# A change to a kernel

A Trainium2 kernel in Tile. Each change is traced through the code before it is run; then its result is given, and at the end why.

## The inputs

From the reference program:

~~~python
D_MODEL = 1024
BATCH = 1
SEQ = 256
DEPTH = 1
N_MIXERS = 2
N_META = 16
POOL_WINDOWS = (2, 4, 8, 16)
POOL_GROUPS = len(POOL_WINDOWS)
POOL_GROUP_DIM = D_MODEL // POOL_GROUPS
MAX_WIN = max(POOL_WINDOWS)
HEAD_DIM = 64
N_HEADS = D_MODEL // HEAD_DIM
ATTN_BLOCK = 128
NEG_INF = -1e30
N_EXPERTS = 32
TOP_K = 4
D_EXPERT = D_MODEL
SWIGLU_LIMIT = 7.0
SWIGLU_ALPHA = 1.702
EXPERT_ROW_BLOCK = 256
DEEPNORM_ALPHA = (2 * DEPTH) ** 0.25
DEEPNORM_BETA = (8 * DEPTH) ** -0.25
LN_EPS = 1e-5
N_POOL_LAYERS = (DEPTH + N_MIXERS - 1) // N_MIXERS
N_FOX_LAYERS = DEPTH // N_MIXERS
kernel_name = 'hybrid_pool_fox_moe_deepnorm'
_drawn_inputs = setup_inputs
def setup_inputs(seed: int = 0) -> dict:
    key = jax.random.key(seed)
    ks = jax.random.split(key, 15)
    d, e, f, h = D_MODEL, N_EXPERTS, D_EXPERT, N_HEADS
    nrm = jax.random.normal
    x = nrm(ks[0], (BATCH, SEQ, d), jnp.float32)
    meta_tokens = nrm(ks[1], (N_META, d), jnp.float32)
    pool_w = nrm(ks[2], (N_POOL_LAYERS, POOL_GROUPS, POOL_GROUP_DIM, POOL_GROUP_DIM), jnp.float32) * (POOL_GROUP_DIM ** -0.5 * DEEPNORM_BETA)
    pool_scale = 1.0 + 0.02 * nrm(ks[3], (N_POOL_LAYERS, d), jnp.float32)
    col_scale = jnp.concatenate([jnp.ones((2 * d,), jnp.float32),
                                 jnp.full((d,), DEEPNORM_BETA, jnp.float32),
                                 jnp.ones((h,), jnp.float32)])
    attn_w_in = nrm(ks[4], (N_FOX_LAYERS, d, 3 * d + h), jnp.float32) * (d ** -0.5) * col_scale
    attn_b_f = jax.random.uniform(ks[5], (N_FOX_LAYERS, h), jnp.float32, minval=1.0, maxval=4.0)
    attn_w_out = nrm(ks[6], (N_FOX_LAYERS, d, d), jnp.float32) * (d ** -0.5 * DEEPNORM_BETA)
    ln_g = 1.0 + 0.02 * nrm(ks[7], (DEPTH, 2, d), jnp.float32)
    ln_b = 0.01 * nrm(ks[8], (DEPTH, 2, d), jnp.float32)
    router_w = nrm(ks[9], (DEPTH, d, e), jnp.float32) * (d ** -0.5)
    router_b = 0.01 * nrm(ks[10], (DEPTH, e), jnp.float32)
    w1 = nrm(ks[11], (DEPTH, e, d, 2 * f), jnp.float32) * (d ** -0.5)
    b1 = 0.01 * nrm(ks[12], (DEPTH, e, 2 * f), jnp.float32)
    w2 = nrm(ks[13], (DEPTH, e, f, d), jnp.float32) * (f ** -0.5 * DEEPNORM_BETA)
    b2 = 0.01 * nrm(ks[14], (DEPTH, e, d), jnp.float32)
    return {'x': x, 'meta_tokens': meta_tokens, 'pool_w': pool_w, 'pool_scale': pool_scale,
            'attn_w_in': attn_w_in, 'attn_b_f': attn_b_f, 'attn_w_out': attn_w_out,
            'ln_g': ln_g, 'ln_b': ln_b, 'router_w': router_w, 'router_b': router_b,
            'w1': w1, 'b1': b1, 'w2': w2, 'b2': b2}
def setup_inputs(seed=0):
    import zlib
    import numpy as np
    out = dict(_drawn_inputs(seed))
    spreads = {}
    factors = {'meta_tokens': 2.838,
     'pool_scale': 3.574,
     'router_b': 3.761,
     'b1': 8.0,
     'b2': 8.0,
     'ln_b': 2.736}
    for name, (base, spread) in spreads.items():
        noise = np.random.default_rng([zlib.crc32(name.encode()), seed]).standard_normal(out[name].shape)
        drawn = base * np.exp(spread * noise) if base else spread * noise
        out[name] = __import__('jax').numpy.asarray(drawn.astype(out[name].dtype))
    for name, factor in factors.items():
        out[name] = (out[name] * factor).astype(out[name].dtype)
    return out
~~~

## The kernel

This version passes the check below.

~~~python
from contextlib import ExitStack
import concourse.bass as bass
import concourse.tile as tile
from concourse import mybir
from concourse.bass import ds
from concourse.masks import make_identity
from concourse._compat import with_exitstack
F32 = mybir.dt.float32
BF16 = mybir.dt.bfloat16
I32 = mybir.dt.int32
U32 = mybir.dt.uint32
AF = mybir.ActivationFunctionType
ALU = mybir.AluOpType
AX = mybir.AxisListType
P = 128
D = 1024
SEQ = 256
NT = SEQ // P
N_META = 16
WINDOWS = (2, 4, 8, 16)
G = len(WINDOWS)
GD = D // G
E = 32
K = 4
CAP = 64
KC = D // P
LIMIT = 7.0
SWIGLU_ALPHA = 1.702
DN_ALPHA = 2.0 ** 0.25
EPS = 1e-5
W_BUFS = 4
WARM = 4
REST = 8
LEN = N_META + SEQ
AUX = 5 * KC + E + KC * E
@with_exitstack
def moe_trunk(ctx: ExitStack, tc: tile.TileContext, x, pool_w, aux_in, b1_in, w1, w2, w2_last, b2, out):
    nc = tc.nc
    const = ctx.enter_context(tc.tile_pool(name="const", bufs=1))
    small = ctx.enter_context(tc.tile_pool(name="small", bufs=2))
    mid = ctx.enter_context(tc.tile_pool(name="mid", bufs=2))
    wpool = ctx.enter_context(tc.tile_pool(name="wpool", bufs=W_BUFS))
    psum = ctx.enter_context(tc.tile_pool(name="psum", bufs=1, space=bass.MemoryType.PSUM))
    def bank(tag, bufs):
        return psum.tile([P, 512], F32, tag=tag, name=f"ps_{tag}", bufs=bufs)
    def bank_h():
        return bank("h", 2)
    turns = [0, 0]
    def bank_t(i=None):
        if i is None:
            i = turns[0] = 1 - turns[0]
        return bank(f"t{i}", 1)
    def bank_y():
        return bank("y", 1)
    def bank_o(i=None):
        if i is None:
            i = turns[1] = (turns[1] + 1) % 3
        return bank(f"o{i}", 1)
    ident = const.tile([P, P], F32, name="ident")
    make_identity(nc, ident)
    slots = const.tile([P, CAP], F32, name="slots")
    eids = const.tile([P, E], F32, name="eids")
    ones_f = const.tile([P, P], F32, name="ones_f")
    nc.vector.memset(ones_f, 1.0)
    eps_in = const.tile([P, 1], F32, name="eps_in")
    nc.vector.memset(eps_in, EPS / DN_ALPHA ** 2)
    eps_out = const.tile([P, 1], F32, name="eps_out")
    nc.vector.memset(eps_out, EPS)
    root = const.tile([P, 1], F32, name="root")
    ones_b = const.tile([P, P], BF16, name="ones_b")
    nc.vector.memset(ones_b, 1.0)
    before = const.tile([P, P], BF16, name="before")
    h = const.tile([P, NT, D], F32, name="h")
    b2r = const.tile([E + 1, D], F32, name="b2r")
    aux = const.tile([P, AUX], F32, name="aux")
    b1 = const.tile([P, 2 * KC * E], F32, name="b1")
    psT, g0T, b0T, g1T, b1nT = (aux[:, i * KC:(i + 1) * KC] for i in range(5))
    rb = aux[:, 5 * KC:5 * KC + E]
    rw = aux[:, 5 * KC + E:].rearrange("p (k e) -> p k e", e=E)
    b1T = b1.rearrange("p (c e u) -> p c e u", c=KC, u=2)
    gates = const.tile([P, NT, E], F32, name="gates")
    place = const.tile([P, NT, E], F32, name="place")
    over = const.tile([1, 1], I32, name="over")
    def spread(row, i, p):
        for k in range(4):
            spread.last = nc.tensor.matmul(p[:, k * P:(k + 1) * P], rhs=ident, start=True, stop=True,
                                           lhsT=row[:, 4 * i + k:4 * i + k + 1].to_broadcast([P, P]))
        return p
    def columns():
        return [mid.tile([P, KC // 2, 2 * CAP], F32, tag=f"xg{i}", name=f"xg{i}") for i in range(2)]
    def stats(st, z, i):
        nc.vector.bn_stats(st[:, i, :], z[i])
    def moments(z, mv, st=None):
        if st is None:
            st = small.tile([P, 2, 6], F32, name="ln_st")
            for i in range(2):
                stats(st, z, i)
        nc.vector.bn_aggr(mv, st)
    def rstd(mv, eps):
        v = small.tile([P, NT], F32, name="ln_v")
        y = small.tile([P, NT], F32, name="ln_y")
        a = small.tile([P, NT], F32, name="ln_a")
        rstd.root = nc.scalar.activation(a, mv[:, :, 1], AF.Sqrt, bias=eps)
        nc.vector.tensor_scalar(v, mv[:, :, 1], eps, -0.5, op0=ALU.add, op1=ALU.mult)
        nc.vector.reciprocal(y, a)
        nc.vector.tensor_mul(a, y, y)
        nc.vector.tensor_mul(a, a, v)
        nc.vector.scalar_tensor_tensor(y, a, 1.5, y, op0=ALU.add, op1=ALU.mult)
        return y
    def halves(t):
        return [t[:, i:i + 512] for i in range(0, D, 512)]
    def dispatch(places, d):
        for t in range(NT):
            nc.vector.tensor_tensor(d[:, t], slots.unsqueeze(1).to_broadcast([P, 2, CAP]),
                                    places[:, t].unsqueeze(2).to_broadcast([P, 2, CAP]), op=ALU.is_equal)
    def gather(d, xg, banks):
        n = KC // len(banks)
        for b, bank_b in enumerate(banks):
            p = bank_b()
            for k in range(b * n, (b + 1) * n):
                for t in range(NT):
                    nc.tensor.matmul(p[:, (k % n) * P:(k % n + 1) * P], lhsT=h[:, t, k * P:(k + 1) * P],
                                     rhs=d[:, t].rearrange("p i s -> p (i s)"), start=(t == 0), stop=(t == NT - 1))
            for k in range(b * n, (b + 1) * n):
                pk = p[:, (k % n) * P:(k % n + 1) * P]
                if k < 4:
                    gx = nc.scalar.activation(xg[0][:, k, :], pk, AF.Identity, scale=g0T[:, k:k + 1],
                                              bias=b0T[:, k:k + 1])
                else:
                    nc.vector.tensor_scalar(xg[1][:, k - 4, :], pk, g0T[:, k:k + 1], b0T[:, k:k + 1],
                                            op0=ALU.mult, op1=ALU.add)
        return gx
    g1_b = const.tile([P, D], F32, name="g1_b")
    b1_b = const.tile([P, D], F32, name="b1_b")
    xg0 = columns()
    d0 = mid.tile([P, NT, 2, CAP], F32, tag="disp", name="d0")
    with tc.tile_pool(name="pro", bufs=1) as pro:
        xT = pro.tile([P, KC, LEN], F32, name="xT")
        zT = xT[:, :, N_META:]
        pw = pro.tile([P, G, 2, GD], F32, name="pw")
        xv = x.rearrange("p (k s) -> p k s", k=KC)
        pv = pool_w.rearrange("p (g c d) -> p g c d", g=G, c=2)
        nc.sync.dma_start(out=aux, in_=aux_in)
        for i in (1, 0):
            nc.sync.dma_start(out=xT[:, 4 * i:4 * i + 4], in_=xv[:, 4 * i:4 * i + 4])
            nc.sync.dma_start(out=pw[:, 2 * i:2 * i + 2], in_=pv[:, 2 * i:2 * i + 2])
        nc.sync.dma_start(out=b1, in_=b1_in)
        nc.scalar.dma_start(out=b2r, in_=b2)
        diff = pro.tile([P, P], F32, name="diff")
        nc.gpsimd.iota(diff, pattern=[[1, P]], base=0, channel_multiplier=-1, allow_small_or_imprecise_dtypes=True)
        nc.gpsimd.iota(slots, pattern=[[1, CAP]], base=0, channel_multiplier=0, allow_small_or_imprecise_dtypes=True)
        nc.gpsimd.iota(eids, pattern=[[1, E]], base=0, channel_multiplier=0, allow_small_or_imprecise_dtypes=True)
        nc.vector.tensor_scalar(before, diff, 0.0, None, op0=ALU.is_gt)
        def warm(n, p):
            for _ in range(n):
                w = nc.tensor.matmul(p, lhsT=ones_f, rhs=ones_f.unsqueeze(1).to_broadcast([P, 4, P]),
                                     start=True, stop=True)
            return w
        w = warm(WARM, bank_t())
        nc.scalar.activation(root, eps_in, AF.Sqrt)
        rg = pro.tile([P, KC, 2 * E], F32, name="rg")
        minus = pro.tile([P, P], F32, name="minus")
        nc.vector.memset(minus, -1.0)
        nc.vector.tensor_tensor(rg[:, :, :E], rw, g0T.unsqueeze(2).to_broadcast([P, KC, E]), op=ALU.mult)
        nc.vector.tensor_tensor(rg[:, :, E:], rw, b0T.unsqueeze(2).to_broadcast([P, KC, E]), op=ALU.mult)
        pc = bank_y()
        with tc.issue_after(w.ins):
            for k in range(KC):
                w = nc.tensor.matmul(pc[:, :2 * E], lhsT=minus, rhs=rg[:, k, :], start=(k == 0), stop=(k == KC - 1))
        with tc.issue_after(w.ins):
            warm(2, bank_t())
        cg = pro.tile([P, 2 * E], F32, name="cg")
        nc.scalar.copy(cg, pc[:, :2 * E])
        psc = pro.tile([P, KC], F32, name="psc")
        for g, wd in enumerate(WINDOWS):
            nc.scalar.mul(psc[:, 2 * g:2 * g + 2], psT[:, 2 * g:2 * g + 2], 1.0 / (wd * DN_ALPHA))
        uT = pro.tile([P, G, 2, SEQ], F32, name="uT")
        def pool(g):
            wd = WINDOWS[g]
            v = xT[:, 2 * g:2 * g + 2]
            n, s = 1, v
            while 2 * n < wd:
                s2 = pro.tile([P, 2, LEN], F32, tag=f"s{n % 3}", name="s2")
                nc.vector.tensor_tensor(s2[:, :, 2 * n - 1:], s[:, :, 2 * n - 1:], s[:, :, n - 1:LEN - n], op=ALU.add)
                s, n = s2, 2 * n
            o, lo = uT[:, g], N_META
            if wd == 2:
                nc.vector.tensor_tensor(o, v[:, :, lo - 1:LEN - 1], v[:, :, lo:], op=ALU.subtract)
            else:
                nc.vector.tensor_tensor(o, s[:, :, lo:], s[:, :, lo - n:LEN - n], op=ALU.add)
                nc.vector.scalar_tensor_tensor(o, v[:, :, lo:], -float(wd), o, op0=ALU.mult, op1=ALU.add)
        def mix(g, p):
            for c2 in range(2):
                for c in range(2):
                    nc.tensor.matmul(p[:, c2 * SEQ:(c2 + 1) * SEQ], lhsT=pw[:, g, c, c2 * P:(c2 + 1) * P],
                                     rhs=uT[:, g, c, :], start=(c == 0), stop=(c == 1))
        def sum_up(g, p):
            for c2 in range(2):
                k = 2 * g + c2
                nc.vector.scalar_tensor_tensor(zT[:, k], p[:, c2 * SEQ:(c2 + 1) * SEQ], psc[:, k:k + 1], zT[:, k],
                                               op0=ALU.mult, op1=ALU.add)
        pz = {g: b() for g, b in ((3, bank_h), (2, bank_h), (1, lambda: bank_o(2)), (0, bank_y))}
        for g in (3, 2, 1, 0):
            pool(g)
            mix(g, pz[g])
            if g == 1:
                sum_up(3, pz[3])
        for g in (2, 1, 0):
            sum_up(g, pz[g])
        nc.vector.tensor_sub(cg[:, E:], rb, cg[:, E:])
        zs = [[bank_t() for _ in range(NT)], [bank_o(t) for t in range(NT)]]
        mv = pro.tile([P, NT, 2], F32, name="mv")
        sts = [pro.tile([P, 2, 6], F32, name=f"st{t}") for t in range(NT)]
        def turn(i):
            for t in range(NT):
                for k in range(4):
                    nc.tensor.transpose(zs[i][t][:, k * P:(k + 1) * P], zT[:, 4 * i + k, t * P:(t + 1) * P], ident)
                nc.vector.bn_stats(sts[t][:, i, :], zs[i][t])
        turn(1)
        pls = [bank_h() for _ in range(NT)]
        for t in range(NT):
            for k in range(4, KC):
                nc.tensor.matmul(pls[t][:, :E], lhsT=zT[:, k, t * P:(t + 1) * P], rhs=rg[:, k, :E],
                                 start=(k == 4), stop=False)
        turn(0)
        for t in range(NT):
            for k in range(4):
                nc.tensor.matmul(pls[t][:, :E], lhsT=zT[:, k, t * P:(t + 1) * P], rhs=rg[:, k, :E],
                                 start=False, stop=(k == 3))
        for t in range(NT):
            nc.vector.bn_aggr(mv[:, t, :], sts[t])
        rs = rstd(mv, eps_in)
        nmr = pro.tile([P, NT], F32, name="nmr")
        nc.vector.scalar_tensor_tensor(nmr, mv[:, :, 0], -1.0, rs, op0=ALU.mult, op1=ALU.mult)
        logits = pro.tile([P, NT, E], F32, name="logits")
        top_v = pro.tile([P, NT, 8], F32, name="top_v")
        top_i = pro.tile([P, NT, 8], U32, name="top_i")
        top_f = pro.tile([P, NT, 8], F32, name="top_f")
        neg = pro.tile([P, NT], F32, name="neg")
        ex = pro.tile([P, NT, K], F32, name="ex")
        exs = pro.tile([P, NT], F32, name="exs")
        eq = pro.tile([P, NT, K, E], F32, name="eq")
        mask = pro.tile([P, NT, E], F32, name="mask")
        mask_b = pro.tile([P, NT, E], BF16, name="mask_b")
        for t in range(NT):
            nc.vector.scalar_tensor_tensor(logits[:, t, :], cg[:, :E], mv[:, t, 0:1], pls[t][:, :E],
                                           op0=ALU.mult, op1=ALU.add)
            nc.vector.scalar_tensor_tensor(logits[:, t, :], logits[:, t, :], rs[:, t:t + 1], cg[:, E:],
                                           op0=ALU.mult, op1=ALU.add)
        for i in range(2):
            for t in range(NT):
                nc.scalar.activation(h[:, t, i * 512:(i + 1) * 512], zs[i][t], AF.Identity,
                                     scale=rs[:, t:t + 1], bias=nmr[:, t:t + 1])
        def last_row(row, dst):
            for i in range(2):
                nc.scalar.copy(dst[:, i * 512:(i + 1) * 512], spread(row, i, bank_y()))
        last_row(g1T, g1_b)
        with tc.issue_after(spread.last.ins):
            warm(1, bank_o(2))
        for t in range(NT):
            nc.vector.max(top_v[:, t, :], logits[:, t, :])
            nc.vector.max_index(top_i[:, t, :], top_v[:, t, :], logits[:, t, :])
        nc.vector.tensor_copy(top_f, top_i)
        for t in range(NT):
            nc.vector.tensor_tensor(eq[:, t], eids.unsqueeze(1).to_broadcast([P, K, E]),
                                    top_f[:, t, :K].unsqueeze(2).to_broadcast([P, K, E]), op=ALU.is_equal)
            nc.vector.tensor_reduce(mask[:, t, :], eq[:, t].rearrange("p k e -> p e k"), axis=AX.X, op=ALU.add)
        nc.vector.tensor_copy(mask_b, mask)
        pp = bank_o(2)
        nc.tensor.matmul(pp[:, 0:E], lhsT=before, rhs=mask_b[:, 0, :], start=True, stop=True)
        nc.tensor.matmul(pp[:, E:2 * E], lhsT=before, rhs=mask_b[:, 1, :], start=True, stop=False)
        nc.tensor.matmul(pp[:, E:2 * E], lhsT=ones_b, rhs=mask_b[:, 0, :], start=False, stop=True)
        nc.tensor.matmul(pp[0:1, 2 * E:3 * E], lhsT=ones_b[:, 0:1], rhs=mask_b[:, 0, :], start=True, stop=False)
        nc.tensor.matmul(pp[0:1, 2 * E:3 * E], lhsT=ones_b[:, 0:1], rhs=mask_b[:, 1, :], start=False, stop=True)
        nc.vector.scalar_tensor_tensor(place, pp[:, :2 * E].rearrange("p (t e) -> p t e", t=NT), 1.0, mask,
                                       op0=ALU.add, op1=ALU.mult)
        nc.vector.tensor_scalar_add(place, place, -1.0)
        dispatch(place[:, :, 0:2], d0)
        gx = gather(d0, xg0, (bank_t, bank_t, bank_o, bank_o))
        nc.vector.tensor_scalar_mul(neg, top_v[:, :, 0], -1.0)
        with tc.issue_after(gx.ins):
            for t in range(NT):
                nc.scalar.activation(ex[:, t, :], top_v[:, t, :K], AF.Exp, bias=neg[:, t:t + 1],
                                     accum_out=exs[:, t:t + 1])
        nc.vector.reciprocal(exs, exs)
        for t in range(NT):
            nc.vector.tensor_scalar_mul(ex[:, t, :], ex[:, t, :], exs[:, t:t + 1])
            nc.vector.tensor_mul(eq[:, t], eq[:, t], ex[:, t, :].unsqueeze(2).to_broadcast([P, K, E]))
            nc.vector.tensor_reduce(gates[:, t, :], eq[:, t].rearrange("p k e -> p e k"), axis=AX.X, op=ALU.add)
        most = small.tile([1, 1], F32, name="most")
        nc.vector.tensor_reduce(most, pp[0:1, 2 * E:3 * E], axis=AX.X, op=ALU.max)
        nc.vector.tensor_copy(over, most)
    work = ctx.enter_context(tc.tile_pool(name="work", bufs=1))
    acc = work.tile([P, NT, D], F32, name="acc")
    def load_w1(src, pieces=((0, 4), (0, 4))):
        v = src.rearrange("(i p j) f -> i p j f", p=P, j=4)
        ts = []
        for i, js in enumerate(pieces):
            wt = wpool.tile([P, 4, 2 * D], F32, tag="w", name="w1t")
            for j, j2 in zip(js, js[1:]):
                nc.sync.dma_start(out=wt[:, j:j2], in_=v[i][:, j:j2])
            ts.append(wt)
        return lambda k: ts[k // 4][:, k % 4, :]
    def load_w2(src, js=(0, KC)):
        v = src.rearrange("(p j) f -> p j f", j=KC)
        wt = wpool.tile([P, KC, D], F32, tag="w", name="w2t")
        for j, j2 in zip(js, js[1:]):
            nc.sync.dma_start(out=wt[:, j:j2], in_=v[:, j:j2])
        return lambda k: wt[:, k, :].rearrange("p (c o s) -> p o c s", c=2, o=2)
    def load_w2_halves():
        ts = wpool.tile([P, 2, KC, 512], F32, tag="w", name="w2h")
        for c, pieces in enumerate(((0, 4, 8), (0, 4, 6, 8))):
            for k, k2 in zip(pieces, pieces[1:]):
                nc.sync.dma_start(out=ts[:, c, k:k2], in_=w2_last[c, :, k:k2])
        return [ts[:, c] for c in range(2)]
    def dispatched(places):
        d = mid.tile([P, NT, 2, CAP], F32, tag="disp", name="disp")
        dispatch(places, d)
        return d
    def slot_rows(d, gate):
        dg = work.tile([P, NT, 2, CAP], F32, tag="dg", name="dg", bufs=1)
        nc.vector.tensor_mul(dg, d, gate.unsqueeze(3).to_broadcast([P, NT, 2, CAP]))
        s = work.tile([P, 2, SEQ], F32, tag="srow", name="srow", bufs=2)
        p = bank_t()
        for t in range(NT):
            nc.tensor.transpose(p[:, t * P:(t + 1) * P], dg[:, t].rearrange("p i s -> p (i s)"), ident)
        nc.scalar.copy(s[:, 0], p[:, :SEQ])
        nc.scalar.copy(s[:CAP, 1], p[CAP:, :SEQ])
        nc.scalar.copy(s[CAP:, 1], p[:CAP, :SEQ])
        return s
    def mlp_in(xcols, w1k):
        ph = [bank_h() for _ in range(2)]
        for k in range(KC):
            wk = w1k(k)
            for u in range(2):
                for hf in range(2):
                    last[k // 4] = nc.tensor.matmul(ph[u][hf * CAP:(hf + 1) * CAP], lhsT=xcols(k),
                                                    rhs=wk[:, u * D + hf * 512:u * D + (hf + 1) * 512],
                                                    start=(k == 0), stop=(k == KC - 1))
        return ph
    def swiglu(ph, bias, banks=(bank_t, bank_t)):
        pre = []
        for u in range(2):
            hs = work.tile([P, 512], F32, tag="hs", name="hs", bufs=3)
            nc.scalar.copy(hs, ph[u])
            pt = banks[u]()
            for j in range(4):
                nc.tensor.transpose(pt[:, j * P:(j + 1) * P], hs[:, j * P:(j + 1) * P], ident)
            a = work.tile([P, KC, CAP], F32, tag=f"a{u}", name=f"a{u}", bufs=1)
            nc.vector.tensor_add(a, pt.rearrange("p (c s) -> p c s", s=CAP),
                                 bias[:, :, u].unsqueeze(2).to_broadcast([P, KC, CAP]))
            pre.append(a)
        gate, up = pre
        nc.vector.tensor_scalar_min(gate, gate, LIMIT)
        sig = work.tile([P, KC, CAP], F32, tag="sig", name="sig", bufs=1)
        nc.scalar.activation(sig, gate, AF.Sigmoid, scale=SWIGLU_ALPHA)
        nc.vector.tensor_scalar(up, up, LIMIT, -LIMIT, op0=ALU.min, op1=ALU.max)
        nc.vector.tensor_mul(gate, gate, sig)
        act = work.tile([P, KC, CAP], F32, tag="act", name="act", bufs=2)
        nc.vector.scalar_tensor_tensor(act.rearrange("p c s -> p (c s)"), up.rearrange("p c s -> p (c s)"), 1.0,
                                       gate.rearrange("p c s -> p (c s)"), op0=ALU.add, op1=ALU.mult)
        return act
    def rows_of(o, i):
        r = (o ^ i) * CAP
        return slice(r, r + CAP)
    def out_evac(py, y, cols, i):
        for o in range(2):
            r = rows_of(o, i)
            if o:
                nc.scalar.copy(y[r, o, cols], py[o])
            else:
                nc.vector.tensor_copy(y[r, o, cols], py[o])
    def mlp_out(act, w2k, y, i, to=bank_y):
        p = to()
        py = [p[rows_of(o, i)] for o in range(2)]
        for n in range(KC):
            hf, j = divmod(n, 4)
            wk = w2k(n)
            for o in range(2):
                nc.tensor.matmul(py[o], lhsT=act[:, 2 * j + hf, :], rhs=wk[:, o],
                                 start=(n == 0), stop=(n == KC - 1))
        out_evac(py, y, slice(0, 512), i)
    def mlp_out_half(py, act, wt, ks):
        for n in ks:
            hf, j = divmod(n, 4)
            for o in range(2):
                nc.tensor.matmul(py[o], lhsT=act[:, 2 * j + hf, :], rhs=wt[:, n, o * 256:(o + 1) * 256],
                                 start=(n == 0), stop=(n == KC - 1))
    def outputs():
        return work.tile([P, 2, 512], F32, tag="y", name="y", bufs=2)
    def combine(y, s, first=False):
        for t in range(NT):
            for o in range(2):
                p = bank_o()
                nc.tensor.matmul(p, lhsT=s[:, o, t * P:(t + 1) * P], rhs=y[:, o, :], start=True, stop=True)
                a = acc[:, t, :].rearrange("p (c o s) -> p o c s", c=2, o=2)[:, o]
                pv = p.rearrange("p (c s) -> p c s", c=2)
                if first:
                    nc.vector.tensor_copy(a, pv)
                else:
                    nc.vector.tensor_add(a, a, pv)
    def add_rest():
        for i in range(2):
            sl = slice(i * 512, (i + 1) * 512)
            p = spread(g0T, i, bank_o())
            for t in range(NT):
                r = work.tile([P, 512], F32, tag="hs", name="rest", bufs=3)
                nc.vector.tensor_mul(r, h[:, t, sl], p)
                nc.vector.scalar_tensor_tensor(acc[:, t, sl], r, DN_ALPHA, acc[:, t, sl], op0=ALU.mult, op1=ALU.add)
        p = bank_o()
        for t in range(NT):
            nc.tensor.transpose(p[:E, t * P:(t + 1) * P], gates[:, t, :], ident)
        gT = work.tile([E + 1, SEQ], F32, name="gT")
        nc.vector.memset(gT[E:E + 1, :], DN_ALPHA)
        nc.scalar.copy(gT[:E], p[:E, :SEQ])
        for t in range(NT):
            for i in range(2):
                p = bank_o()
                sl = slice(i * 512, (i + 1) * 512)
                nc.tensor.matmul(p, lhsT=gT[:, t * P:(t + 1) * P], rhs=b2r[:, sl], start=True, stop=True)
                nc.vector.tensor_add(acc[:, t, sl], acc[:, t, sl], p)
    def store(z, g, b, sts=(None, None)):
        mv, os = small.tile([P, NT, 2], F32, name="ln_mv"), []
        for t in range(NT):
            moments(z[t], mv[:, t, :], sts[t])
            os.append([o.rearrange("p k s -> p (k s)") for o in columns()])
        rs = rstd(mv, eps_out)
        for t in range(NT):
            for i in range(2):
                nc.vector.scalar_tensor_tensor(os[t][i], z[t][i], mv[:, t, 0:1], halves(g)[i],
                                               op0=ALU.subtract, op1=ALU.mult)
        for t in range(NT):
            for i in range(2):
                nc.vector.scalar_tensor_tensor(os[t][i], os[t][i], rs[:, t:t + 1], halves(b)[i],
                                               op0=ALU.mult, op1=ALU.add)
                nc.sync.dma_start(out=out[t * P:(t + 1) * P, i * 512:(i + 1) * 512], in_=os[t][i])
    def overflow():
        with tc.For_i(0, E, 1) as e:
            pe = work.tile([P, NT, 2], F32, tag="pe", name="pe", bufs=2)
            ge = work.tile([P, NT, 2], F32, tag="ge", name="ge", bufs=2)
            be = work.tile([P, KC, 1, 2], F32, tag="be", name="be", bufs=2)
            nc.vector.tensor_copy(pe[:, :, 0:1], place[:, :, ds(e, 1)])
            nc.vector.tensor_scalar_add(pe[:, :, 1:2], place[:, :, ds(e, 1)], -float(CAP))
            for i in range(2):
                nc.vector.tensor_copy(ge[:, :, i:i + 1], gates[:, :, ds(e, 1)])
            nc.vector.tensor_copy(be, b1T[:, :, ds(e, 1), :])
            w1k = load_w1(w1[ds(e, 1)].rearrange("e d f -> (e d) f"))
            w2k = load_w2(w2[ds(e, 1)].rearrange("e d f -> (e d) f"))
            for c in range(1, SEQ // CAP, 2):
                nc.vector.tensor_scalar_add(pe, pe, -float(CAP if c == 1 else 2 * CAP))
                d = dispatched(pe)
                xg = columns()
                gather(d, xg, (bank_o, bank_o))
                s = slot_rows(d, ge)
                y = outputs()
                for i in range(2):
                    ph = mlp_in(lambda k: xg[k // 4][:, k % 4, i * CAP:(i + 1) * CAP], w1k)
                    mlp_out(swiglu(ph, be[:, :, 0, :]), w2k, y, i)
                combine(y, s)
    pairs, acts, w2s, last = {}, {}, {}, [None, None]
    def prepare(pair):
        d = dispatched(place[:, :, 2 * pair:2 * pair + 2])
        s = slot_rows(d, gates[:, :, 2 * pair:2 * pair + 2])
        xg = columns()
        gather(d, xg, (bank_o, bank_o))
        pairs[pair] = s, outputs(), xg
    def finish(e, to=bank_y):
        pair, i = divmod(e, 2)
        mlp_out(acts[e], w2s[e], pairs[pair][1], i, to)
    pairs[0] = None, None, xg0
    z = []
    def onto(y, s, c, last=False):
        for t in range(NT):
            for o in range(2):
                nc.tensor.matmul(z[t][c][:, o * 256:(o + 1) * 256], lhsT=s[:, o, t * P:(t + 1) * P],
                                 rhs=y[:, o, c * 256:(c + 1) * 256], start=False, stop=last and o == 1,
                                 skip_group_check=True)
    for e in range(E):
        pair, i = divmod(e, 2)
        js = (0, 4) if e < E - 5 else (0, 2, 4)
        w1k = load_w1(w1[e], (js, js if e < E - 1 else (0, 2, 3, 4)))
        for x in range(max(e - 1, 0), e + (e == E - 3)):
            if e <= E - 3:
                w2s[x] = load_w2(w2[x], [2 * j for j in js])
        if i == 0:
            xg = pairs[pair][-1]
        ph = mlp_in(lambda k: xg[k // 4][:, k % 4, i * CAP:(i + 1) * CAP], w1k)
        if e == 0:
            with tc.issue_after(last[1].ins):
                pairs[0] = slot_rows(d0, gates[:, :, 0:2]), outputs(), xg0
        elif e <= E - 3:
            if i and pair:
                s, y, _ = pairs[pair - 1]
                with tc.issue_after(last[0].ins):
                    combine(y, s, pair == 1)
            finish(e - 1)
        acts[e] = swiglu(ph, b1T[:, :, e, :], (bank_t, bank_t) if e < E - 2 else (lambda: bank_t(0), bank_y))
        if e == E - 1:
            nc.scalar.activation(root, acts[e][:, 0, 0:1], AF.Sqrt, scale=0.0, bias=eps_out)
        if i and e + 1 < E:
            prepare(pair + 1)
        if e == REST:
            with tc.issue_after(last[1].ins):
                add_rest()
        if e == REST + 4:
            with tc.issue_after(last[1].ins):
                last_row(b1nT, b1_b)
        if e == E - 3:
            finish(e, lambda: bank_t(0))
            s, y, _ = pairs[pair]
            z += [[bank_o(), bank_o()], [bank_o(), bank_t(1)]]
            for t in range(NT):
                for c in range(2):
                    nc.tensor.matmul(z[t][c], lhsT=ident, rhs=acc[:, t, c * 512:(c + 1) * 512], start=True, stop=False,
                                     skip_group_check=True)
            for c in range(2):
                onto(y, s, c)
    s, y, _ = pairs[E // 2 - 1]
    mlp_out(acts[E - 2], load_w2(w2[E - 2], (0, 2, 4, 6, 8)), y, 0, bank_h)
    wts = load_w2_halves()
    sts = [small.tile([P, 2, 6], F32, name="ln_st") for _ in range(NT)]
    pys = []
    for c in range(2):
        p = (bank_h, bank_y)[c]()
        pys.append([p[rows_of(o, 1), :256] for o in range(2)])
    def close(c):
        out_evac(pys[c], y, slice(c * 256, (c + 1) * 256), 1)
        onto(y, s, c, True)
        for t in range(NT):
            stats(sts[t], z[t], c)
    mlp_out_half(pys[0], acts[E - 1], wts[0], range(KC))
    mlp_out_half(pys[1], acts[E - 1], wts[1], range(4))
    close(0)
    mlp_out_half(pys[1], acts[E - 1], wts[1], range(4, KC))
    close(1)
    store(z, g1_b, b1_b, sts)
    with tc.issue_after(rstd.root.ins):
        for t in range(NT):
            for c in range(2):
                nc.scalar.copy(acc[:, t, c * 512:(c + 1) * 512], z[t][c])
    n_over = nc.values_load(over[0:1, 0:1], min_val=0, max_val=SEQ)
    with tc.If(n_over > CAP):
        overflow()
        store([halves(acc[:, t, :]) for t in range(NT)], g1_b, b1_b)
def kernel(**inputs):
    import numpy as np
    import concourse.bacc as bacc
    from concourse.bass_utils import run_bass_kernel_spmd
    f = {n: np.asarray(a) for n, a in inputs.items()}
    pw = f["pool_w"].reshape(G, 2, P, GD).transpose(2, 0, 1, 3).reshape(P, -1)
    b1t = f["b1"].reshape(E, 2, 2, 4, P).transpose(4, 3, 2, 0, 1).reshape(P, -1)
    aux = [f["pool_scale"].reshape(KC, P).T, f["ln_g"].reshape(2, KC, P)[0].T, f["ln_b"].reshape(2, KC, P)[0].T,
           f["ln_g"].reshape(2, KC, P)[1].T, f["ln_b"].reshape(2, KC, P)[1].T,
           np.broadcast_to(f["router_b"].reshape(1, E), (P, E)),
           f["router_w"].reshape(KC, P, E).transpose(1, 0, 2).reshape(P, -1)]
    x = np.concatenate([f["meta_tokens"], f["x"].reshape(SEQ, D)])
    laid = {
        "x": x.T.reshape(KC, P, LEN).transpose(1, 0, 2).reshape(P, -1),
        "pool_w": pw,
        "aux": np.concatenate(aux, axis=1),
        "b1": b1t,
        "w1": f["w1"].reshape(E, KC // 4, 4, P, 2 * D).transpose(0, 1, 3, 2, 4).reshape(E, D, 2 * D),
        "w2": f["w2"].reshape(E, KC, P, D).transpose(0, 2, 1, 3).reshape(E, D, D),
        "w2_last": f["w2"].reshape(E, KC, P, 2, 512)[-1].transpose(2, 1, 0, 3),
        "b2": np.concatenate([f["b2"].reshape(E, D), f["ln_b"].reshape(2, D)[:1]]),
    }
    nc = bacc.Bacc("TRN2", target_bir_lowering=False, num_devices=1)
    arrays, args = {}, []
    for name, a in laid.items():
        a = np.ascontiguousarray(a)
        arrays[f"in_{name}"] = a
        args.append(nc.dram_tensor(f"in_{name}", a.shape, mybir.dt.from_np(a.dtype), kind="ExternalInput").ap())
    args.append(nc.dram_tensor("out", (SEQ, D), F32, kind="ExternalOutput").ap())
    with tile.TileContext(nc) as tc:
        moe_trunk(tc, *args)
    r = run_bass_kernel_spmd(nc, [arrays], core_ids=[0])
    return r.results[0]["out"].reshape(1, SEQ, D)
~~~

## The check

Each version is built for the chip and then run in the instruction-level simulator with its race detector on. The run must end, and the outputs must be finite and agree with the reference within bounds. A version can fail by a data race, a semaphore race, a deadlock, NaN or inf, wrong values, a read of memory that it has not written, or a refusal by the build. The simulator fills memory that was never written with NaN and refuses most reads of bytes that still belong to an earlier tile. Tile gives a tile its slot at its first write; tiles of one tag take their slots in the order in which the code first writes them, while other ready work may be reordered; a deadlock over slots is found when the kernel is built.

## Change 1, to the kernel above

~~~diff
--- before.py
+++ after.py
@@ -88,14 +88,6 @@
         return p
     def columns():
         return [mid.tile([P, KC // 2, 2 * CAP], F32, tag=f"xg{i}", name=f"xg{i}") for i in range(2)]
-    def stats(st, z, i):
-        nc.vector.bn_stats(st[:, i, :], z[i])
-    def moments(z, mv, st=None):
-        if st is None:
-            st = small.tile([P, 2, 6], F32, name="ln_st")
-            for i in range(2):
-                stats(st, z, i)
-        nc.vector.bn_aggr(mv, st)
     def rstd(mv, eps):
         v = small.tile([P, NT], F32, name="ln_v")
         y = small.tile([P, NT], F32, name="ln_y")
@@ -107,8 +99,6 @@
         nc.vector.tensor_mul(a, a, v)
         nc.vector.scalar_tensor_tensor(y, a, 1.5, y, op0=ALU.add, op1=ALU.mult)
         return y
-    def halves(t):
-        return [t[:, i:i + 512] for i in range(0, D, 512)]
     def dispatch(places, d):
         for t in range(NT):
             nc.vector.tensor_tensor(d[:, t], slots.unsqueeze(1).to_broadcast([P, 2, CAP]),
@@ -384,8 +374,9 @@
         for n in ks:
             hf, j = divmod(n, 4)
             for o in range(2):
-                nc.tensor.matmul(py[o], lhsT=act[:, 2 * j + hf, :], rhs=wt[:, n, o * 256:(o + 1) * 256],
-                                 start=(n == 0), stop=(n == KC - 1))
+                w = nc.tensor.matmul(py[o], lhsT=act[:, 2 * j + hf, :], rhs=wt[:, n, o * 256:(o + 1) * 256],
+                                     start=(n == 0), stop=(n == KC - 1))
+        return w
     def outputs():
         return work.tile([P, 2, 512], F32, tag="y", name="y", bufs=2)
     def combine(y, s, first=False):
@@ -419,21 +410,23 @@
                 sl = slice(i * 512, (i + 1) * 512)
                 nc.tensor.matmul(p, lhsT=gT[:, t * P:(t + 1) * P], rhs=b2r[:, sl], start=True, stop=True)
                 nc.vector.tensor_add(acc[:, t, sl], acc[:, t, sl], p)
-    def store(z, g, b, sts=(None, None)):
+    def store(z, sts):
         mv, os = small.tile([P, NT, 2], F32, name="ln_mv"), []
         for t in range(NT):
-            moments(z[t], mv[:, t, :], sts[t])
+            nc.vector.bn_aggr(mv[:, t, :], sts[t])
             os.append([o.rearrange("p k s -> p (k s)") for o in columns()])
         rs = rstd(mv, eps_out)
-        for t in range(NT):
-            for i in range(2):
-                nc.vector.scalar_tensor_tensor(os[t][i], z[t][i], mv[:, t, 0:1], halves(g)[i],
+        def apart(v):
+            return v.rearrange("p (c s) -> p c s", c=2)
+        for t in range(NT):
+            for o in range(2):
+                nc.vector.scalar_tensor_tensor(apart(os[t][o]), z[t][o], mv[:, t, 0:1], by_tile(g1_b)[:, o],
                                                op0=ALU.subtract, op1=ALU.mult)
         for t in range(NT):
-            for i in range(2):
-                nc.vector.scalar_tensor_tensor(os[t][i], os[t][i], rs[:, t:t + 1], halves(b)[i],
+            for o in range(2):
+                nc.vector.scalar_tensor_tensor(apart(os[t][o]), apart(os[t][o]), rs[:, t:t + 1], by_tile(b1_b)[:, o],
                                                op0=ALU.mult, op1=ALU.add)
-                nc.sync.dma_start(out=out[t * P:(t + 1) * P, i * 512:(i + 1) * 512], in_=os[t][i])
+                nc.sync.dma_start(out=out[t * P:(t + 1) * P, o * 512:(o + 1) * 512], in_=os[t][o])
     def overflow():
         with tc.For_i(0, E, 1) as e:
             pe = work.tile([P, NT, 2], F32, tag="pe", name="pe", bufs=2)
@@ -469,19 +462,21 @@
         mlp_out(acts[e], w2s[e], pairs[pair][1], i, to)
     pairs[0] = None, None, xg0
     z = []
-    def onto(y, s, c, last=False):
-        for t in range(NT):
-            for o in range(2):
-                nc.tensor.matmul(z[t][c][:, o * 256:(o + 1) * 256], lhsT=s[:, o, t * P:(t + 1) * P],
-                                 rhs=y[:, o, c * 256:(c + 1) * 256], start=False, stop=last and o == 1,
-                                 skip_group_check=True)
+    def by_tile(v):
+        return v.rearrange("p (c o s) -> p o c s", c=2, o=2)
+    def onto(y, s, cols, i=None, last=False):
+        for t in range(NT):
+            for o in range(2):
+                r = slice(0, P) if i is None else rows_of(o, i)
+                w = nc.tensor.matmul(z[t][o][:, cols], lhsT=s[r, o, t * P:(t + 1) * P], rhs=y[r, o, cols],
+                                     start=False, stop=last, skip_group_check=True)
+        return w
     for e in range(E):
         pair, i = divmod(e, 2)
-        js = (0, 4) if e < E - 5 else (0, 2, 4)
-        w1k = load_w1(w1[e], (js, js if e < E - 1 else (0, 2, 3, 4)))
+        w1k = load_w1(w1[e], ((0, 4), (0, 4) if e < E - 1 else (0, 2, 3, 4)))
         for x in range(max(e - 1, 0), e + (e == E - 3)):
             if e <= E - 3:
-                w2s[x] = load_w2(w2[x], [2 * j for j in js])
+                w2s[x] = load_w2(w2[x])
         if i == 0:
             xg = pairs[pair][-1]
         ph = mlp_in(lambda k: xg[k // 4][:, k % 4, i * CAP:(i + 1) * CAP], w1k)
@@ -510,38 +505,48 @@
             s, y, _ = pairs[pair]
             z += [[bank_o(), bank_o()], [bank_o(), bank_t(1)]]
             for t in range(NT):
-                for c in range(2):
-                    nc.tensor.matmul(z[t][c], lhsT=ident, rhs=acc[:, t, c * 512:(c + 1) * 512], start=True, stop=False,
+                for o in range(2):
+                    nc.tensor.matmul(z[t][o], lhsT=ident, rhs=by_tile(acc[:, t])[:, o], start=True, stop=False,
                                      skip_group_check=True)
-            for c in range(2):
-                onto(y, s, c)
+            onto(y, s, slice(0, 512))
     s, y, _ = pairs[E // 2 - 1]
     mlp_out(acts[E - 2], load_w2(w2[E - 2], (0, 2, 4, 6, 8)), y, 0, bank_h)
     wts = load_w2_halves()
-    sts = [small.tile([P, 2, 6], F32, name="ln_st") for _ in range(NT)]
+    sts = [small.tile([P, 4, 6], F32, name="ln_st") for _ in range(NT)]
     pys = []
     for c in range(2):
         p = (bank_h, bank_y)[c]()
         pys.append([p[rows_of(o, 1), :256] for o in range(2)])
     def close(c):
-        out_evac(pys[c], y, slice(c * 256, (c + 1) * 256), 1)
-        onto(y, s, c, True)
-        for t in range(NT):
-            stats(sts[t], z[t], c)
+        cols = slice(c * 256, (c + 1) * 256)
+        out_evac(pys[c], y, cols, 1)
+        w = onto(y, s, cols, 1, c == 1)
+        for t in range(NT):
+            for o in range(2):
+                nc.vector.bn_stats(sts[t][:, 2 * c + o, :], z[t][o][:, cols])
+        return w
     mlp_out_half(pys[0], acts[E - 1], wts[0], range(KC))
-    mlp_out_half(pys[1], acts[E - 1], wts[1], range(4))
-    close(0)
-    mlp_out_half(pys[1], acts[E - 1], wts[1], range(4, KC))
+    w = onto(y, s, slice(0, 512), 0)
+    with tc.issue_after(w.ins):
+        w = mlp_out_half(pys[1], acts[E - 1], wts[1], range(4))
+    with tc.issue_after(w.ins):
+        w = close(0)
+    with tc.issue_after(w.ins):
+        mlp_out_half(pys[1], acts[E - 1], wts[1], range(4, KC))
     close(1)
-    store(z, g1_b, b1_b, sts)
+    store([[z[t][o].rearrange("p (c s) -> p c s", c=2) for o in range(2)] for t in range(NT)], sts)
     with tc.issue_after(rstd.root.ins):
         for t in range(NT):
-            for c in range(2):
-                nc.scalar.copy(acc[:, t, c * 512:(c + 1) * 512], z[t][c])
+            for o in range(2):
+                nc.scalar.copy(by_tile(acc[:, t])[:, o], z[t][o].rearrange("p (c s) -> p c s", c=2))
     n_over = nc.values_load(over[0:1, 0:1], min_val=0, max_val=SEQ)
     with tc.If(n_over > CAP):
         overflow()
-        store([halves(acc[:, t, :]) for t in range(NT)], g1_b, b1_b)
+        sts = [small.tile([P, 2, 6], F32, name="ln_st2") for _ in range(NT)]
+        for t in range(NT):
+            for i in range(2):
+                nc.vector.bn_stats(sts[t][:, i, :], acc[:, t, i * 512:(i + 1) * 512])
+        store([[by_tile(acc[:, t])[:, o] for o in range(2)] for t in range(NT)], sts)
 def kernel(**inputs):
     import numpy as np
     import concourse.bacc as bacc
@@ -574,4 +579,4 @@
     with tile.TileContext(nc) as tc:
         moe_trunk(tc, *args)
     r = run_bass_kernel_spmd(nc, [arrays], core_ids=[0])
-    return r.results[0]["out"].reshape(1, SEQ, D)
+    return r.results[0]["out"].reshape(SEQ, 2, 2, 256).transpose(0, 2, 1, 3).reshape(1, SEQ, D)
~~~

### Trace

1. The hunks in order.
- `stats`, `moments` and `halves` are removed; their callers are rewritten.
- `mlp_out_half` returns its last matmul.
- `store(z, sts)` takes `[P, 2, 256]` views, reads `by_tile(g1_b)` and `by_tile(b1_b)`, and writes `out` columns `o*512`.
- `by_tile` is new. `onto` indexes `z[t][o]` by column group `o`, with an optional 64-row slice `r`.
- The loads of `w1[27..31]` and `w2[26..29]` use fewer pieces, same tag `w`.
- The seed of `z` reads `by_tile(acc[:, t])[:, o]`; one `onto` over 512 columns follows.
- `sts` becomes `[P, 4, 6]`; `close` takes four `bn_stats` slots; expert 30 gets its own `onto(..., 0)`; three `issue_after` blocks are added.
- The copy back into `acc`, the overflow statistics (tag `ln_st2`) and the host reshape change.

2. Layout of `y`. `load_w2` views a row as `(c o s)` with s = 256, so `wk[:, o]` is columns c*512 + o*256 + s, and `y[r, o, c*256+s]` holds that column. `by_tile` uses the same split, so the seed puts column c*512 + o*256 + s at `z[t][o][:, c*256+s]`. `onto` adds `y[r, o, cols]` at `cols`: matching. In `mlp_out_half`, `wt[:, n, o*256:(o+1)*256]` of half c goes to `y[r, o, c*256:(c+1)*256]`, again matching.

3. Output order. The store writes device column o*512 + c*256 + s. The host does `reshape(SEQ, 2, 2, 256)` as (o, c, s) and `transpose(0, 2, 1, 3)` to (c, o, s). Device column 256 (o=0, c=1) lands at 512; device column 512 (o=1, c=0) lands at 256. Gain and bias use `by_tile` against `apart(os[t][o])`, so each column meets its own value. The overflow store passes `by_tile(acc[:, t])[:, o]`, the same order.

4. Rows. `rows_of(o, i)` is `(o ^ i) * CAP`. `s[:, 0]` holds expert i at rows i*64; `s[:, 1]` is swapped, expert 1 at rows 0-63 and expert 0 at 64-127. For i=0: o=0 rows 0-63, o=1 rows 64-127. For i=1: o=0 rows 64-127, o=1 rows 0-63. `s[r]` and `y[r]` select the same expert and start at the same partition, 0 or 64, which is a legal row position.

5. Who writes `y` before each read? At e=29, `pairs[14]`'s `y` has half i=0 from `finish(28)` and half i=1 from `finish(e, ...)`, all 512 columns, before `onto(y, s, slice(0, 512))`. For pair 15, `mlp_out(acts[E - 2], ..., y, 0, bank_h)` writes the i=0 rows over 512 columns before `onto(..., 0)`. `out_evac(pys[c], y, cols, 1)` writes the i=1 rows of `cols` before `onto(y, s, cols, 1, ...)`. Each expert is added once per column.

6. Written-bits. Each `z[t][o]` gets `start=True` over all 128 partitions and 512 columns, 2 KiB, one bank. Every later write has `start=False` and accumulates. The four tiles are o-tags (three distinct turns) and `t1`; expert 30 and 31 transposes use `bank_t(0)` and `bank_y`, so no other `start=True` reaches those banks. `stop`: `close(0)` now passes `last=False`, and `bn_stats` reads columns 0-255 before `close(1)` writes 256-511. The Trainium skill, PSUM — Partial Sum Buffer, states that a synchronised read in the middle of a group is allowed and that the last flag has no observable effect. The writes carry `skip_group_check=True`. The read and the following PE write share a tile, so Tile orders them.

7. New hazard: TensorE writes into one bank from different row tiles. Take `z[0][0]`. `onto(..., 0)` writes it from rows 0-63 (K=64, M=128, all four quadrants, columns 0-511). `close(0)` writes it from rows 64-127, columns 0-255. `z[0][1]` gets rows 64-127 first, then rows 0-63. The same skill page states that different row tiles cannot access one bank at the same time, that software must synchronise them, and that such writes raise the collision error. Tile gives two TensorE instructions queue order only, and `issue_after` adds a NoSync edge, not a semaphore.

8. Does a data dependency close step 7? Order on PE: `mlp_out_half(pys[0])`, `onto(..., 0)` (4 matmuls), `mlp_out_half(pys[1], range(4))` (8 matmuls), then `close(0)`'s `onto`. The last waits on `out_evac(pys[0])`, which waits on the completion of `mlp_out_half(pys[0])`, issued before `onto(..., 0)`. That semaphore covers nothing later than `pys[0]`. `w2_last` evacuation does not read `z`, and the `bn_stats` on `z` come only after `close(0)`'s matmuls. So no semaphore chain runs from `onto(..., 0)` to `close(0)`'s `onto`.

9. Do the eight matmuls in between close it? They use `lhsT=act[:, 2*j+hf, :]`, K=128 rows, M=64, into bank `y`. The Trainium skill, TensorE: Matmul & The Clock Gate, states that matmuls start and end in program order, while different row tiles overlap. A full-row matmul occupies the row groups of both tiles, and eight of 256 columns lie between the two writers. On the chip the first writer ends before these end, and the second ends after; they do not stream side by side. Whether the race detector credits that separation is not in the printed lines. The `issue_after` chain fixes part of this interleaving: `pys[1]` after the last i=0 matmul, `close(0)` after the last `pys[1]` matmul.

10. Other pairs across tiles. Within one `onto` call consecutive matmuls alternate rows 0-63 and 64-127 but go to different banks (`z[t][0]`, `z[t][1]`). `close(0)` and `close(1)` use the same rows per bank and are split by `bn_stats`. The K=128 writes at e=29 precede `onto(..., 0)` with `mlp_in` for experts 30 and 31 and DVE-ordered work between.

11. Statistics. Slots `2*c + o` are 0, 1, 2, 3, each over 256 columns, equal counts, all written before `bn_aggr`. `ln_st` has two tiles in `bufs=2`; `ln_st2` is a new tag with two tiles, 48 bytes each. Growth is under 200 bytes per partition. `os` takes two tiles per `xg` tag, as `bufs=2` allows.

12. Operands. `scalar_tensor_tensor` has one PSUM tensor input, `z`, a 3-D view with `[P, 2, 256]` on all sides; the SBUF inputs start at partition 0. The seed's moving operand is 2 × 256 = 512 strided columns into one bank. `by_tile` is defined before `store` is first called.

13. Slots and edges. The load changes keep three `w` tiles per expert, so the slot order is unchanged. `pys[0]` takes an `h` slot after expert 31's `hs` copies; `pys[1]` takes `y` after its up-transpose is read. The NoSync edges point backward in program order, and `onto(..., 0)` needs only earlier work, so no cycle forms.

14. Weighing. Layout, coverage, accumulation bits and slots close. The riskiest new access is `onto(y, s, cols, 1, c == 1)` in `close(0)`, writing banks last written from the other row tile with no semaphore between. What separates them is `with tc.issue_after(w.ins): w = mlp_out_half(pys[1], ..., range(4))`, eight full-row matmuls in program order. A PSUM conflict report there is the main possible failure, with a group check on the mid-group `bn_stats` second. Neither is certain on the printed lines, so the forecast is a pass.

Verdict before the run: it passes the check (chance of passing: 62 in 100).

### Result

The version failed with a data race.

~~~text
PsumBankConflict: PSUM bank conflict (core 0): PE WRITE(ps_t1_3719) and the earlier PE WRITE(ps_t1_3719) both use PSUM bank 0, partitions 0-31, and nothing orders them: the earlier instruction is PE instruction #2251 and engine PE is only synchronized with PE instructions through #2250. PSUM collision: two Tensor Engine matmuls from different row tiles (stationary operands at SBUF partitions 64 and 0, tiling mode 64x128) write the same PSUM bank quadrant (partitions 0-127 and 0-127) without ordering. The PE array runs different row tiles of one tiling mode concurrently; on trn2 this is NRT error 1004 (PSUM_COLLISION) at 4 or more fp32 columns per matmul and silently wrong sums at 1-2 columns.
Prior Instruction I-3910 :  PE Matmult out=[dt.float32@ps_t1_3719_set:[[512, 128], [1, 512]]] in=[dt.float32@y_3696_set+66048:[[1024, 64], [1, 512]], dt.float32@srow_3661_set+33152:[[512, 64], [1, 128]]] start_tensor_calc=False stop_tensor_calc=False tile_size=(64, 128) tile_position=(64, 0) 
Current Instruction I-3924 :  PE Matmult out=[dt.float32@ps_t1_3719_set:[[512, 128], [1, 256]]] in=[dt.float32@y_3696_set+512:[[1024, 64], [1, 256]], dt.float32@srow_3661_set+384:[[512, 64], [1, 128]]] start_tensor_calc=False stop_tensor_calc=False tile_size=(64, 128) tile_position=(0, 0)  update:S[PE_49]++1
~~~

## Trying a fix

Steps 7 and 8 found it: #2251, from partition 64, is `onto(..., 0)`'s last matmul, into `z[1][1]`; I-3924 is `close(0)`'s, from partition 0. PE is synchronized only through #2250. The repair must put #2251 before the `pys[0]` matmuls that `out_evac` waits for.

~~~diff
--- before.py
+++ after.py
@@ -526,7 +526,8 @@
                 nc.vector.bn_stats(sts[t][:, 2 * c + o, :], z[t][o][:, cols])
         return w
-    mlp_out_half(pys[0], acts[E - 1], wts[0], range(KC))
+    mlp_out_half(pys[0], acts[E - 1], wts[0], range(4))
     w = onto(y, s, slice(0, 512), 0)
     with tc.issue_after(w.ins):
+        mlp_out_half(pys[0], acts[E - 1], wts[0], range(4, KC))
         w = mlp_out_half(pys[1], acts[E - 1], wts[1], range(4))
     with tc.issue_after(w.ins):
~~~

Both closing `pys[0]` matmuls now follow all of `onto(..., 0)` in PE order. `out_evac` waits for their completion, and `close(0)`'s `onto` waits for the evacuated `y`, so a semaphore chain covers #2251. `close(1)` keeps each bank's row tile. No slot or byte is added, and the edges point backward. The remaining risk is a fault hidden so far, such as the mid-group `bn_stats` or the host order; a pass is likely. Chance of passing: 86 in 100.

The patched version passed the check.

The run confirms that the check accepts a chain over `onto(..., 0)`; on a chip the patched version was not run. It cures the fault and keeps the change. It orders eight `pys[0]` matmuls where the last of each `o` would do, so none of the eight may fill a wait before `onto(..., 0)`. "The repair must put #2251 before" is too strong: keeping one row tile per bank would also do. "Now follow all of `onto(..., 0)`" is too strong as well: `w.ins` is only its last matmul, into `z[1][1]`, and no printed edge ties the other three, which write other banks, to the eight. The run passed with the order that the scheduler gave them.

## Why change 1 failed

The deciding rule is in the Trainium skill, PSUM — Partial Sum Buffer: software must synchronise different row tiles that write one bank. Before the change `onto` used all 128 rows, so queue order sufficed.

Harm on a chip is unsettled: a true overlap gives error 1004, but eight full-row matmuls lay between the two writers as traced, and the skill says matmuls start and end in order.

The trace in hindsight. Step 7 found the hazard, and step 9 set it aside: "Whether the race detector credits that separation is not in the printed lines." The rule cited in step 7 asks for synchronisation, not distance. Step 14 then named `issue_after` as "What separates them", although step 7 had already called that edge NoSync. With no semaphore chain found in step 8, the forecast should have been a failure. Step 9's "they do not stream side by side" is likewise an inference from issue order.

Step 8 takes `mlp_out_half(pys[0])` before `onto(..., 0)` as fixed, although no printed edge orders those two. The message shows only `z[1][1]` unordered, so its "no semaphore chain" may be too wide: likely the scheduler issued part of `onto(..., 0)` ahead of a `pys[0]` matmul that `out_evac` waits for. The patched version makes that order certain for the last of the four, which is the one reported. The phrase "`w2_last` evacuation" means `out_evac`. The second suspicion in step 14, the mid-group `bn_stats`, remains in the patched version and was not refused.

To carry over. When a change splits an accumulating matmul into row slices, list the row tile of every TensorE writer of each PSUM bank and quadrant. Writers from two different row tiles of one tiling mode, with only queue order, `issue_after` or intervening matmuls between them, are unsynchronised.
